# A change to a kernel

A Trainium2 kernel in raw Bass. Each change is traced through the code before it is run; then its result is given, and at the end why.

## The inputs

From the reference program:

~~~python
D_MODEL = 1024
BATCH = 1
SEQ = 1024
DEPTH = 1
DEC_BATCH = 8
DEC_SEQ = 4
PAST_LEN = 2048
PAGE_SIZE = 128
NORM_EPS = 1e-6
GDN_HEADS = 8
GDN_DK = 128
GDN_DV = 128
GDN_CONV = 4
GDN_CHUNK = 64
GDN_QK_WIDTH = GDN_HEADS * GDN_DK
GDN_WIDTH = GDN_HEADS * GDN_DV
GDN_CONV_DIM = 2 * GDN_QK_WIDTH + GDN_WIDTH
SWA_Q_HEADS = 16
SWA_KV_HEADS = 4
SWA_HEAD_DIM = 64
SWA_GROUP = SWA_Q_HEADS // SWA_KV_HEADS
SWA_WIDTH = SWA_Q_HEADS * SWA_HEAD_DIM
SWA_KV_WIDTH = SWA_KV_HEADS * SWA_HEAD_DIM
WINDOW = 128
IN_SIZES = (GDN_QK_WIDTH, GDN_QK_WIDTH, GDN_WIDTH, GDN_WIDTH, GDN_HEADS, GDN_HEADS, SWA_WIDTH, SWA_KV_WIDTH, SWA_KV_WIDTH, D_MODEL, D_MODEL)
IN_DIM = sum(IN_SIZES)
N_GROUPS = 4
EXPERTS_PER_GROUP = 8
N_EXPERTS = N_GROUPS * EXPERTS_PER_GROUP
TOP_K = 2
EXPERT_FF = 512
MOE_BLOCK = 128
kernel_name = 'hybrid_gdn_swa_sink_hmoe_step'
~~~

The reference program's inputs, by name, type and shape:

~~~text
x_prompt: float32 [1, 1024, 1024]
x_sample: float32 [8, 4, 1024]
state_gdn: float32 [1, 8, 8, 128, 128]
state_conv: float32 [1, 8, 3, 3072]
cache_k_win: float32 [1, 8, 128, 4, 64]
cache_v_win: float32 [1, 8, 128, 4, 64]
c_prompt: float32 [1, 1024]
c_sample: float32 [8, 1024]
w_ada: float32 [1, 1024, 6144]
b_ada: float32 [1, 6144]
g_mix_pre: float32 [1, 1024]
g_mix_post: float32 [1, 1024]
g_ffn_pre: float32 [1, 1024]
g_ffn_post: float32 [1, 1024]
w_in: float32 [1, 1024, 7696]
conv_w: float32 [1, 4, 3072]
a_log: float32 [1, 8]
dt_bias: float32 [1, 8]
gdn_norm: float32 [1, 128]
sinks: float32 [1, 16]
w_br_gdn: float32 [1, 1024, 1024]
w_br_swa: float32 [1, 1024, 1024]
w_out: float32 [1, 1024, 1024]
w_group: float32 [1, 1024, 4]
b_group: float32 [1, 4]
w_router: float32 [1, 1024, 32]
b_router: float32 [1, 32]
w_gate: float32 [1, 32, 1024, 512]
w_up: float32 [1, 32, 1024, 512]
w_down: float32 [1, 32, 512, 1024]
~~~

## The kernel

This version passes the check below. Parts that the changes do not touch are left out, as marked.

~~~python
from contextlib import ExitStack
import concourse.bass as bass
from concourse import mybir
ACT = mybir.ActivationFunctionType
ALU = mybir.AluOpType
AX_X = mybir.AxisListType.X
F32 = mybir.dt.float32
F32R = mybir.dt.float32r
I32 = mybir.dt.int32
U32 = mybir.dt.uint32
P = 128
D = 1024
KD = D // P
T = 1024
NB, TS = 8, 4
NS = NB * TS
NT = T // P
TA = T + NS
H, DK = 8, 128
CONV = 4
QH, KVH, DH = 16, 4, 64
GQ = QH // KVH
WIN = 128
NG, EG = 4, 8
NE = NG * EG
FF = 512
# ... lines 27 to 29 left out
CA = 4096
CQB = CA + 2 * H
# ... lines 32 to 39 left out
def kmajor(w):
    return w.rearrange("(k p) n -> p k n", p=P)
# ... lines 42 to 45 left out
class Kit:
    def __init__(self, nc, ctx):
        self.nc, self.ctx = nc, ctx
    def sb(self, name, shape, dt=F32):
        return self.ctx.enter_context(self.nc.sbuf_tensor(name, shape, dt))
    def sb_reused(self, name, shape):
        at = -(-self.nc.sbuf_base // 32) * 32
        raw = self.sb(name, shape)
        return raw, self.nc.alloc_sbuf_tensor_at(name + "_r", shape, F32R, offset=at)
    def psum(self, name, shape=(P, 512)):
        return self.ctx.enter_context(self.nc.psum_tensor(name, list(shape), F32))
    def sem(self, name):
        return self.ctx.enter_context(self.nc.semaphore(name))
# ... lines 59 to 100 left out
def front(nc, c, x_prompt, x_sample, c_prompt, c_sample, w_ada, b_ada, g_pre, w_in, a_log, dt_bias, conv_w, state_conv):
    R = 1 + NB
# ... lines 103 to 112 left out
    with ExitStack() as ctx:
# ... lines 114 to 117 left out
        brow, two = k.sb("ada_bias", [1, 6 * D]), k.sb("ada_two", [1, R])
# ... lines 119 to 130 left out
        B = [k.psum(f"fr_b{n}") for n in range(8)]
# ... lines 132 to 137 left out
        mul, modded, m_turned, m_ready = k.sem("mod_mul"), k.sem("mod_rows_out"), k.sem("mod_turned"), k.sem("mod_T_ready")
# ... lines 139 to 141 left out
        ab_mul, ab_copied, ab_turned, cleared = k.sem("ab_mul"), k.sem("ab_copied"), k.sem("ab_turned"), k.sem("ab_cleared")
        va, vb, vv, vp = k.sem("ab_act"), k.sem("ab_act2"), k.sem("ab_dve"), k.sem("ab_pe")
        src = kmajor(w_ada[0])
        xT = lambda n: B[4 + n // 2][:, (n % 2) * TG:(n % 2 + 1) * TG]
        with nc.Block() as block:
            @block.sync
            def _(sp):
                def load(n):
                    g, kk = divmod(n, KD)
                    sp.dma_start(w[n % RING][:], src[:, kk, g * GC:(g + 1) * GC]).then_inc(w_loaded[n % RING], 16)
# ... lines 152 to 372 left out
def delta_prompt(nc, c, w_in, gdn_norm, out_state):
# ... lines 374 to 380 left out
    with ExitStack() as ctx:
# ... lines 382 to 384 left out
        hh, hl = k.sb("gd_hh", [P, KD, TA], F32R), c.hT_r
# ... lines 386 to 393 left out
        S = k.sb("gd_S", [P, P])
        vn = k.sb("gd_vn", [P, P])
        grp = lambda n: [k.sb(f"gd_{n}{g}", [P, C4]) for g in range(2)]
        E, DT, qd, qkm, AT, Y, YT, T1, k2, kdt, vt = (grp(n) for n in (
            "E", "DT", "qd", "qkm", "AT", "Y", "YT", "T1", "k2", "kdt", "vt"))
        nwT = k2
        am = [[k.sb(f"gd_am{g}{b}", [P, C4]) for b in range(2)] for g in range(2)]
        kt = E
# ... lines 402 to 406 left out
        pv = k.psum("gd_pv")
        sem = k.sem
# ... lines 409 to 412 left out
        halo, staged, qk_taps, qk_proj, qk_evac, v_proj, v_evac, z_proj, z_evac = (sem("gd_" + n) for n in (
# ... lines 414 to 421 left out
        at_out, blocks_in, eyes, cleared, zeros_out, solving, solved, y_out = (sem("gd_" + n) for n in (
            "at_out", "blocks_in", "eyes", "cleared", "zeros_out", "solving", "solved", "y_out"))
        wt, nw, s_zero, vps, vns, sps, ss, o_sq, o_sum, o_log, o_root, o_gate, o_done, stored = (sem("gd_" + n) for n in (
# ... lines 425 to 443 left out
        with nc.Block() as block:
# ... lines 445 to 451 left out
            def _(sp):
                def load(t, j):
                    sp.dma_start(w[t][:], wsrc[:, :, bass.ds(j * P + (CQ, CK, CV, CZ)[t], P)]).then_inc(w_loaded[t], 16)
# ... lines 455 to 526 left out
            def _(act):
# ... lines 528 to 565 left out
                def body(i, nxt):
# ... lines 567 to 600 left out
                    for l in (4, 5, 6):
                        for g in range(2):
# ... lines 603 to 605 left out
                            else:
                                nc.scalar.activation(v4(T1[g][HP:P, :])[:, :, 0:HP], v4(X[g][0][HP:P, :])[:, :, 0:HP], ACT.Copy).then_inc(t1, 1)
                        if l == 4:
                            for g in range(2):
                                act.wait_ge(vturned, i * 2 + g + 1)
                                nc.scalar.activation(vt[g][:], pp[g][:], ACT.Copy, scale=0.5).then_inc(vts, 1)
# ... lines 612 to 615 left out
                    for g in range(2):
                        act.wait_ge(wt, i * 2 + g + 1)
                        nc.scalar.activation(nwT[g][:], pp[g][:], ACT.Copy, scale=-1.0).then_inc(nw, 1)
# ... lines 619 to 624 left out
                    for g in range(2):
                        act.wait_ge(sps, i * 8 + 4 * g + 4)
# ... lines 627 to 638 left out
                for n in range(KD):
                    nc.scalar.activation(hh[:, n, :], c.hT[:, n, :], ACT.Copy).then_inc(h_high, 1)
# ... lines 641 to 657 left out
            def _(dve):
                def conv(t, j, k0, k1):
                    out, n = (qk_conv, j * 8 + t * 4) if t < 2 else (v_conv, j * 4)
                    if k0 == 0:
# ... lines 662 to 664 left out
                        else:
                            dve.wait_ge(staged, j * 2 + 2)
                            dve.wait_ge(v_evac, j * 3 + 3)
                        nc.vector.tensor_scalar(y[t][:], pre[:, t, 0:T], tw[:, t, 0:1], None, ALU.mult).then_inc(out, 1)
                    for a in range(max(k0, 1), k1):
                        dve.wait_ge(out, n + a)
                        nc.vector.scalar_tensor_tensor(y[t][:], pre[:, t, a:a + T], tw[:, t, a:a + 1], y[t][:], ALU.mult, ALU.add).then_inc(out, 1)
# ... lines 672 to 679 left out
                def solve(i):
                    def step(ins, n):
                        ins.then_inc(solving, 1)
# ... lines 683 to 693 left out
                def body(i, nxt):
                    dve.wait_ge(stored, i * 16)
                    nc.vector.memset(S[:], 0.0).then_inc(s_zero, 1)
                    dve.wait_ge(z_tanh, i + 1)
                    nc.vector.scalar_tensor_tensor(z[:], th[2][:], 1.0, zraw[:], ALU.add, ALU.mult).then_inc(z_silu, 1)
                    dve.wait_ge(staged, i * 2 + 2)
# ... lines 700 to 712 left out
                    for g in range(2):
                        nc.vector.tensor_tensor(qd[g][:], y[0][:, g * C4:(g + 1) * C4], T1[g][:], ALU.mult).then_inc(qds, 1)
# ... lines 715 to 719 left out
                        nc.vector.tensor_tensor(qkm[g][:], X[g][1][:], DT[g][:], ALU.mult).then_inc(qds, 1)
# ... lines 721 to 731 left out
                    for l in (4, 5):
# ... lines 733 to 735 left out
                        for g in range(2):
                            dve.wait_ge(yturned, i * 4 + (l - 4) * 2 + g + 1)
                            nc.vector.tensor_copy(YT[g][:], X[g][1][:]).then_inc(yts, 1)
# ... lines 739 to 743 left out
                    for g in range(2):
# ... lines 745 to 747 left out
                        nc.vector.tensor_tensor(corner(YT[g]), corner(YT[g]), corner(X[g][1]), ALU.subtract).then_inc(yts, 1)
                    for ch in range(NT):
                        dve.wait_ge(vps, i * 8 + ch + 1)
                        nc.vector.tensor_scalar(vn[:], pv[:, 0:P], col(BETA, ch), None, ALU.mult).then_inc(vns, 1)
                        dve.wait_ge(sps, i * 8 + ch + 1)
                        nc.vector.scalar_tensor_tensor(S[:], S[:], col(GE, ch), pps[:, 0:P], ALU.mult, ALU.add).then_inc(ss, 1)
# ... lines 754 to 762 left out
                    for g in range(2):
# ... lines 764 to 768 left out
                        nc.vector.scalar_tensor_tensor(qd[g][:], E[g][:], 0.5, DT[g][:], ALU.mult, ALU.mult).then_inc(o_done, 1)
                low(0, 0)
                for n in range(KD):
                    dve.wait_ge(h_high, n + 1)
                    nc.vector.tensor_tensor(hl[:, n, :], c.hT[:, n, :], hh[:, n, :].bitcast(F32), ALU.subtract).then_inc(h_low, 1)
# ... lines 774 to 785 left out
            def _(pe):
# ... lines 787 to 831 left out
                def body(i, nxt):
                    pe.wait_ge(z_evac, i * 3 + 3)
                    pe.wait_ge(staged, i * 2 + 1)
# ... lines 835 to 872 left out
                    for l in (4, 5, 6):
# ... lines 874 to 898 left out
                        for g in range(2):
# ... lines 900 to 902 left out
                            if l < 6:
                                quad(X[g][0], YT[g], T1[g]).then_inc(p2, 1)
# ... lines 905 to 911 left out
                    for g in range(2):
# ... lines 913 to 915 left out
                        quad(pp[g], k2[g], YT[g]).then_inc(wt, 1)
# ... lines 917 to 921 left out
                    for ch in range(NT):
# ... lines 923 to 928 left out
                        nc.tensor.matmul(pv[:, 0:P], nwT[g][:, at], S[:], start=False, stop=True).then_inc(vps, 1)
                        nc.tensor.matmul(X[g][0][:, at], S[:], qd[g][:, at], start=True, stop=False)
                        if nxt:
                            z_unit(3 * ch, i + 1)
                        pe.wait_ge(vns, i * 8 + ch + 1)
                        nc.tensor.matmul(X[g][0][:, at], vn[:], qkm[g][:, at], start=False, stop=True)
                        nc.tensor.matmul(pps[:, 0:P], kdt[g][:, at], vn[:], start=True, stop=True).then_inc(sps, 1)
# ... lines 936 to 942 left out
                for n in range(KD):
                    pe.wait_ge(h_low, n + 1)
                    for u in range(3):
                        for v, (a, b) in enumerate(passes(0, n, slice(u * C3, (u + 1) * C3))):
                            last = nc.tensor.matmul((pps, pv, pp[0])[u][:, 0:C3], a, b, start=(n == 0 and v == 0), stop=(n == KD - 1 and v == 2))
# ... lines 948 to 954 left out
def conv_outputs(nc, c, w_in, out_p, out_s):
    NTL = 3 * H
    R = NB * (CONV - 1)
    with ExitStack() as ctx:
# ... lines 959 to 963 left out
        ps = [k.psum(f"co_s{n}") for n in range(6)]
        pp = k.psum("co_p")
        oa_loaded = k.sem("co_oa_loaded")
        packed, turned, out, stored = k.sem("co_packed"), k.sem("co_turned"), k.sem("co_out"), k.sem("co_stored")
        with nc.Block() as block:
# ... lines 969 to 987 left out
            def _(sp):
                sp.dma_start(c.wkv[:], kmajor(w_in[0])[:, :, CKB:CKB + 2 * KVH * DH]).then_inc(c.kv_loaded, 16)
                sp.dma_start(c.oaT[:, :, 0:T], c.oa_s.rearrange("h p t -> p h t")).then_inc(oa_loaded, 16)
# ... lines 991 to 994 left out
                sp.wait_ge(oa_loaded, 16)
def delta_sample(nc, c, gdn_norm, state_gdn, out_state):
    HS = H * NS
    with ExitStack() as ctx:
        k = Kit(nc, ctx)
        y = k.sb("ds_y", [P, 3 * H, NB, TS])
        tmp = k.sb("ds_tmp", [P, 3 * H, NB, TS])
        sq = k.sb("ds_sq", [P, 2 * HS])
        gn = k.sb("ds_gn", [P, 1])
        zt = k.sb("ds_zt", [P, HS])
        EG = k.sb("ds_EG", [P, HS])
        qd = k.sb("ds_qd", [P, HS])
        nwT = k.sb("ds_nwT", [P, HS])
# ... lines 1008 to 1046 stand in the diff
                def step(ins):
                    n[0] += 1
                    ins.then_inc(pools, 1)
                    pool.wait_ge(pools, n[0])
                step(nc.gpsimd.memset(bm[:], 1.0))
                step(nc.gpsimd.affine_select(out=bm[:], in_=bm[:], compare_op=ALU.is_ge, fill=0.0, base=0, pattern=[[-TS, NB], [1, NS]], channel_multiplier=0))
                step(nc.gpsimd.affine_select(out=bm[:], in_=bm[:], compare_op=ALU.is_ge, fill=0.0, base=TS - 1, pattern=[[TS, NB], [-1, NS]], channel_multiplier=0))
                step(nc.gpsimd.memset(cm[:], 1.0))
# ... lines 1055 to 1083 stand in the diff
                act.wait_ge(act_s, 4)
                nc.scalar.activation(sq[:], sq[:], ACT.Exp, scale=-0.5).then_inc(act_s, 1)
                act.wait_ge(pes, 2)
# ... lines 1087 to 1092 stand in the diff
                nc.scalar.activation(nwT[:], B[0][:, 0:HS], ACT.Copy, scale=-1.0).then_inc(act_s, 1)
                act.wait_ge(sps, 2 * H)
                nc.scalar.activation(osq[:], pO[:, 0:HS], ACT.Square).then_inc(act_s, 1)
                act.wait_ge(pes, 9)
                nc.scalar.activation(r[:], B[7][:, 0:HS], ACT.Ln, scale=1.0 / DK, bias=c.bias[:, 0:1]).then_inc(act_s, 1)
                act.wait_ge(act_s, 11)
                nc.scalar.activation(r[:], r[:], ACT.Exp, scale=-0.5).then_inc(act_s, 1)
            @block.vector
            def _(dve):
                n = [0]
                def step(ins):
                    n[0] += 1
                    ins.then_inc(vec, 1)
                    dve.wait_ge(vec, n[0])
                taps = c.taps[:].rearrange("p s h j -> p (s h) j")
                tap = lambda j: taps[:, :, j:j + 1].unsqueeze(3).to_broadcast([P, 3 * H, NB, TS])
# ... lines 1109 to 1121 left out
                step(nc.vector.tensor_tensor(qd[:], yf[:, 0:HS], EG[:], ALU.mult))
# ... lines 1123 to 1126 left out
                step(nc.vector.tensor_tensor(h3(AT[:]), h3(AT[:]), par(c.beta).to_broadcast([NS, H, NS]), ALU.mult))
                step(nc.vector.tensor_tensor(qkm[:], B[3][0:NS, 0:HS], DT[:], ALU.mult))
                step(nc.vector.tensor_tensor(h3(a0[:]), h3(AT[:]), m8(c.levels[:, 0]), ALU.mult))
                step(nc.vector.tensor_tensor(h3(a1[:]), h3(AT[:]), m8(c.levels[:, 1]), ALU.mult))
                step(nc.vector.tensor_tensor(h3(YT[:]), m8(c.ident[:]), h3(a0[:]), ALU.subtract))
                dve.wait_ge(kvT, 1)
                for m in range(2):
                    at = slice(m * 512, (m + 1) * 512)
                    step(nc.vector.tensor_copy(kt[:, at], B[4 + m][0:NS, :]))
                    step(nc.vector.tensor_scalar(vt[:, at], B[6 + m][0:NS, :], 0.5, None, ALU.mult))
                step(nc.vector.tensor_tensor(h3(k2[:]), h3(kt[:]), par(c.eg).to_broadcast([NS, H, P]), ALU.mult))
                step(nc.vector.tensor_tensor(h3(kdt[:]), h3(kt[:]), par(c.kd).to_broadcast([NS, H, P]), ALU.mult))
                dve.wait_ge(pes, 5)
# ... lines 1140 to 1157 stand in the diff
                dve.wait_ge(act_s, 12)
                step(nc.vector.scalar_tensor_tensor(c.oaT[:, :, T:TA], h3(o1[:]), 0.5, h3(r[:]), ALU.mult, ALU.mult))
            @block.tensor
            def _(pe):
                def heads(f):
                    for h in range(H):
                        last = f(h, slice(h * NS, (h + 1) * NS))
                    last.then_inc(pes, 1)
# ... lines 1166 to 1185 stand in the diff
                        last = nc.tensor.transpose(B[4 + 2 * s + h // 4][0:NS, (h % 4) * P:(h % 4 + 1) * P], yf[:, at:at + NS], c.ident[:])
# ... lines 1187 to 1217 stand in the diff
    KV = KVH * DH
    with ExitStack() as ctx:
# ... lines 1220 to 1235 stand in the diff
                    at = slice(s * TS, (s + 1) * TS)
                    sp.dma_start(outs[8][0, s, WIN - TS:WIN].rearrange("w h d -> w (h d)"), c.ks[at, 0:KV]).then_inc(stored, 16)
                    sp.dma_start(outs[9][0, s, WIN - TS:WIN].rearrange("w h d -> w (h d)"), c.ks[at, KV:2 * KV]).then_inc(stored, 16)
                sp.wait_ge(stored, 16 * (2 + 2 * NB))
                sp.wait_ge(old, 32)
            @block.gpsimd
            def _(pool):
# ... lines 1243 to 1272 stand in the diff
    SCALE = DH ** -0.5
    with ExitStack() as ctx:
        k = Kit(nc, ctx)
        wq = [k.sb(f"wp_wq{u}", [P, KD, GQ * DH]) for u in range(2)]
        wk = [k.sb(f"wp_wk{u}", [P, KD, 2 * DH]) for u in range(2)]
        qT = k.sb("wp_qT", [P, 2, T])
        kT = k.sb("wp_kT", [P, WIN + T])
        vh = k.sb("wp_vh", [P, NT + 1, DH])
        mask = k.sb("wp_mask", [P, 2, W2])
        nsink = k.sb("wp_nsink", [P, QH])
        nsh = k.sb("wp_nsh", [P, GQ])
        s = [k.sb(f"wp_s{b}", [P, GQ, W2]) for b in range(2)]
        pt = [[k.sb(f"wp_pt{b}{m}", [P, C4]) for m in range(2)] for b in range(2)]
        mx, nm, es, sm, den, rd = ([k.sb(f"wp_{n}{b}", [P, GQ]) for b in range(2)] for n in ("mx", "nm", "es", "sm", "den", "rd"))
        pv, pj = k.psum("wp_values"), k.psum("wp_proj_psum")
        sc = [[k.psum(f"wp_s{b}{m}_psum") for m in range(2)] for b in range(2)]
        tp = [k.psum(f"wp_t{m}") for m in range(2)]
        w_loaded = [k.sem(f"wp_w_loaded{u}") for u in range(2)]
        sk_loaded, made, staged, proj, evacs = (k.sem("wp_" + n) for n in ("sk_loaded", "made", "staged", "proj", "evac"))
        scored, masked, maxed, negged, sunk, exped, es_done, denned, recip, normed, turned, t_act, t_dve, pvs, outs_, nsk = (k.sem("wp_" + n) for n in (
            "scored", "masked", "maxed", "negged", "sunk", "exped", "es_done", "denned", "recip", "normed", "turned", "t_act", "t_dve", "pv", "out", "nsk"))
        src = kmajor(w_in[0])
        PROJ = 6
        def heads(eng, body):
            with eng.Fori(0, KVH - 1) as i:
                body(i, True)
            body(KVH - 1, False)
        with nc.Block() as block:
            @block.sync
            def _(sp):
                sp.dma_start(nsink[:], sinks.to_broadcast([P, QH])).then_inc(sk_loaded, 16)
                def load(u, j):
                    sp.dma_start(wq[u][:], src[:, :, bass.ds(j * GQ * DH + CQB, GQ * DH)]).then_inc(w_loaded[u], 16)
                    for m in range(2):
                        sp.dma_start(wk[u][:, :, m * DH:(m + 1) * DH], src[:, :, bass.ds(j * DH + CKB, DH)]).then_inc(w_loaded[u], 16)
                for u in range(2):
                    load(u, 0)
                with sp.Fori(0, KVH - 1) as i:
                    for u in range(2):
                        sp.wait_ge(proj, i * PROJ + 3 + 3 * u)
                        load(u, i + 1)
            @block.gpsimd
            def _(pool):
                steps = [nc.gpsimd.memset(kT[:, 0:WIN], 0.0), nc.gpsimd.memset(mask[:], 0.0)]
                n = 0
                for ins in steps:
                    n += 1
                    ins.then_inc(made, 1)
# ... lines 1321 to 1326 left out
                with pool.Fori(0, KVH) as i:
                    pool.wait_ge(outs_, i * NT)
                    nc.gpsimd.tensor_copy(vh[:], c.vtok[:, :, bass.ds(i * DH, DH)]).then_inc(staged, 1)
                    for q in range(NT):
# ... lines 1331 to 1333 left out
                        nc.gpsimd.tensor_tensor(s[b][:], s[b][:], rd[b][:].unsqueeze(2).to_broadcast([P, GQ, W2]), ALU.mult).then_inc(normed, 1)
            @block.scalar
            def _(act):
                def evac(n, t, u):
                    act.wait_ge(proj, n + 1)
                    dst = qT[:, t, u * C4:(u + 1) * C4] if t < 2 else kT[:, WIN + u * C4:WIN + (u + 1) * C4]
                    nc.scalar.activation(dst, pj[:], ACT.Copy).then_inc(evacs, 1)
                def body(i, nxt):
                    def ptcopy(q):
                        act.wait_ge(turned, i * NT + q + 1)
                        act.wait_ge(pvs, (i * NT + q - 1) if q >= 1 else i * NT)
                        nc.scalar.activation(pt[q % 2][0][:], tp[0][:], ACT.Copy).then_inc(t_act, 1)
# ... lines 1346 to 1365 left out
            def _(dve):
# ... lines 1367 to 1370 left out
                with dve.Fori(0, KVH) as i:
                    nc.vector.tensor_copy(nsh[:], nsink[:, bass.ds(i * GQ, GQ)]).then_inc(nsk, 1)
# ... lines 1373 to 1376 left out
                    def outcopy(q):
                        dve.wait_ge(pvs, i * NT + q + 1)
                        nc.vector.tensor_copy(c.obT[:, bass.ds(i * 2, 2), q * P:(q + 1) * P], pv[:, 0:2 * P].rearrange("p (t q) -> p t q", t=2)).then_inc(outs_, 1)
                    for q in range(NT):
# ... lines 1381 to 1384 left out
                        for m in range(2):
                            nc.vector.scalar_tensor_tensor(s[b][:].rearrange("p (t a) k -> p a t k", a=2)[:, m], sc[b][m][:].rearrange("p (g k) -> p g k", g=2), SCALE,
                                                           mask[:, min(q, 1), :].unsqueeze(1).to_broadcast([P, 2, W2]), ALU.mult, ALU.add).then_inc(masked, 1)
# ... lines 1388 to 1406 left out
            def _(pe):
# ... lines 1408 to 1415 left out
                def body(i, nxt):
# ... lines 1417 to 1431 left out
                    def values(q):
                        pe.wait_ge(t_act, i * NT + q + 1)
                        pe.wait_ge(t_dve, i * NT + q + 1)
                        pe.wait_ge(outs_, i * NT + q)
                        if q == 0:
                            pe.wait_ge(staged, i + 1)
                        for par in range(2):
                            for m in range(2):
                                last = nc.tensor.matmul(pv[par * DH:(par + 1) * DH, 0:2 * P], vh[:, q + m, :],
                                                        pt[q % 2][m][:].rearrange("p (t a q) -> p t a q", t=2, a=2)[:, :, par, :], start=(m == 0), stop=(m == 1))
                        last.then_inc(pvs, 1)
# ... lines 1443 to 1460 left out
def window_sample(nc, c, cache_k, cache_v, sinks):
    KV = KVH * DH
# ... lines 1463 to 1465 left out
    with ExitStack() as ctx:
# ... lines 1467 to 1481 left out
        B = [k.psum(f"ws_b{n}") for n in range(8)]
        loaded = [k.sem(f"ws_loaded{b}") for b in range(2)]
# ... lines 1484 to 1486 left out
        with nc.Block() as block:
            @block.sync
            def _(sp):
                with nc.allow_non_contiguous_dma(reason="16 sinks"):
                    sp.dma_start(sk[:], sinks.rearrange("a (n g) -> (a g) n", g=GQ)).then_inc(sk_loaded, 16)
                for b in range(2):
                    at = slice(b * HB, (b + 1) * HB)
                    sp.dma_start(kc[b][:], cache_k[0, at].rearrange("b w h d -> w b (h d)")).then_inc(loaded[b], 16)
                    sp.dma_start(vc[b][:], cache_v[0, at].rearrange("b w h d -> w b (h d)")).then_inc(loaded[b], 16)
            @block.gpsimd
            def _(pool):
                n = [0]
                def step(ins):
                    n[0] += 1
                    ins.then_inc(pools, 1)
# ... lines 1502 to 1515 left out
            def _(pe):
# ... lines 1517 to 1526 left out
                for b in range(2):
                    pe.wait_ge(loaded[b], 32)
# ... lines 1529 to 1557 left out
            def _(act):
                for b in range(2):
# ... lines 1560 to 1565 left out
                    nc.scalar.activation(ptc[:].rearrange("p h q -> p (h q)"), B[6][:], ACT.Copy).then_inc(acts, 1)
                    nc.scalar.activation(ptn[:].rearrange("p h q -> p (h q)"), B[7][0:NS, :], ACT.Copy).then_inc(acts, 1)
            @block.vector
            def _(dve):
                n = [0]
                def step(ins):
                    n[0] += 1
                    ins.then_inc(vec, 1)
# ... lines 1574 to 1604 left out
def merge(nc, c, w_in, w_br_gdn, w_br_swa):
    G = 3
    R = TA // G
    FT = D // P
    STEPS = G * FT
    with ExitStack() as ctx:
# ... lines 1611 to 1618 left out
        stored = [k.sem(f"mg_stored{b}") for b in range(2)]
        w_high, w_low, x_round, x_low, x_high, x_high_b, mul, tanhed, halved, added, cleared, padded = (k.sem("mg_" + n) for n in (
# ... lines 1621 to 1638 left out
        with nc.Block() as block:
            @block.sync
            def _(sp):
                def load(q, at):
                    src, c0 = sources[q]
                    sp.dma_start(wl[q][:], src[:, :, bass.ds(at + c0, P)]).then_inc(w_loaded[q], 16)
                def load_next(s, at):
                    for q in range(4):
                        sp.wait_ge(mul, s * 4 + (q + 1))
# ... lines 1648 to 1658 left out
            def _(pool):
                nc.gpsimd.memset(zero[:], 0.0).then_inc(cleared, 1)
                pool.wait_ge(cleared, 1)
                pool.dma_start(c_merged[:, :, TA:(NT + 1) * P], zero[:, 0:KD * (P - NS)].rearrange("p (k q) -> p k q", k=KD)).then_inc(padded, 16)
                pool.dma_start(c.yb[NE * P:NSLOT].rearrange("(b p) d -> p b d", p=P), zero[:].unsqueeze(1).to_broadcast([P, NOV, D])).then_inc(padded, 16)
# ... lines 1664 to 1772 left out
def out_project(nc, c, x_prompt, x_sample, w_out, g_post, g_pre, w_group, b_group, w_router, b_router):
    NL = NG + NE
    with ExitStack() as ctx:
# ... lines 1776 to 1784 left out
        x, hb, hT = ([k.sb(f"op_{n}{b}", [P, D]) for b in range(2)] for n in ("x", "h", "hT"))
# ... lines 1786 to 1794 left out
        cleared, mixed, squared, logged, rooted, us, x1s, vs, h2s, turned, t_act, t_dve, routed, l_out = (k.sem("op_" + n) for n in (
# ... lines 1796 to 1957 left out
def route(nc, c, w_gate, w_up, w_down):
    NT1 = NT + 1
    L = c.logits
    with ExitStack() as ctx:
# ... lines 1962 to 1965 left out
        E = k.sb("rt_E", [P, NT1, NE])
# ... lines 1967 to 2114 left out
def experts(nc, c, w_gate, w_up, w_down):
    with ExitStack() as ctx:
# ... lines 2117 to 2125 left out
        th, two, gu = (k.sb("ex_" + n, [P, FF]) for n in ("th", "two", "gu"))
# ... lines 2127 to 2130 left out
        x_loaded, stored = ([k.sem(f"ex_{n}{b}") for b in range(2)] for n in ("x_loaded", "stored"))
# ... lines 2132 to 2150 left out
        with nc.Block() as block:
            @block.sync
            def _(sp):
                def load(e, b, u):
                    sp.dma_start(unit_tile(wl[b][u], u), expert_unit(w_gate, w_up, w_down, u, e)).then_inc(w_loaded[b][u], 16)
# ... lines 2156 to 2334 left out
def overflow_experts(nc, c, g_post, w_gate, w_up, w_down):
    with ExitStack() as ctx:
# ... lines 2337 to 2342 left out
        th, two, gu, actT = (k.sb("ov_" + n, [P, FF]) for n in ("th", "two", "gu", "actT"))
# ... lines 2344 to 2346 left out
        w_loaded, x_loaded, stored, idxs, turned, t_act, t_dve, ups, tanhed, twos, prods, aturned, a_out, downed, y_act, y_dve = (k.sem("ov_" + n) for n in (
            "w_loaded", "x_loaded", "stored", "idx", "turned", "t_act", "t_dve", "up", "tanhed", "two", "prod", "aturned", "a_out", "downed", "y_act", "y_dve"))
# ... lines 2349 to 2435 left out
def combine(nc, c, y_prompt, y_sample):
    WAYS = 4
    N9 = NT + 1
    with ExitStack() as ctx:
# ... lines 2440 to 2445 left out
        loaded, stored = ([k.sem(f"cb_{n}{b}") for b in range(WAYS)] for n in ("loaded", "stored"))
# ... lines 2447 to 2562 left out
    c.ident, c.ones, c.upper, c.before = (k.sb(n, [P, P]) for n in ("ident", "ones", "upper", "before"))
# ... lines 2564 to 2581 left out
            c.hpar = k.sb("hpar", [P, 6, H, NT + 1])
# ... lines 2583 to 2595 left out
                c.vtok = kw.sb("vtok", [P, NT + 1, KVH * DH])
                kv = ExitStack()
                kw = Kit(nc, kv)
                c.wkv = kw.sb("wkv", [P, KD, 2 * KVH * DH])
# ... lines 2600 to 2603 left out
                c.ks = kw.sb("ks", [NS, 2 * KVH * DH])
                c.qs = kw.sb("qs", [NS, QH * DH])
# ... lines 2606 to 2639 left out
~~~

## The check

Each version is built for the chip and then run in the instruction-level simulator with its race detector on. The run must end, and the outputs must be finite and agree with the reference within bounds. A version can fail by a data race, a semaphore race, a deadlock, NaN or inf, wrong values, a read of memory that it has not written, or a refusal by the build. The simulator fills memory that was never written with NaN and refuses most reads of bytes that still belong to an earlier tile. The race detector takes semaphore waits and drains, with what follows from them, as order. Queue order serves between TensorE's matmuls and transposes, except in the row-tile case below; on another engine it does not order a compute instruction's write after an earlier compute instruction's read, whatever the distance. It also counts as data races, when nothing orders them, two engines on one PSUM bank and 32-partition quadrant, reads included; two matmuls from different row tiles of one tiling mode into one bank and quadrant; and two Pool instructions in which different Q7 cores both read or both write the same 16 partitions, the cores being counted from each operand's start partition. A wait on an engine's compute instruction covers its earlier compute instructions. Most reads of SBUF or PSUM bytes last written under another tensor's name are refused, padding included.

## Change 1, to the kernel above

~~~diff
--- before.py
+++ after.py
@@ -1008,39 +1008,48 @@
         bm = k.sb("ds_blockmask", [P, NB, NS])
         cm = k.sb("ds_colmask", [NS, NB])
         E, DT, AT, qkm, a0, a1, Y, YT, T1 = (k.sb(f"ds_{n}", [NS, HS]) for n in ("E", "DT", "AT", "qkm", "a0", "a1", "Y", "YT", "T1"))
-        kt, k2, kdt, vt = (k.sb(f"ds_{n}", [NS, H * P]) for n in ("kt", "k2", "kdt", "vt"))
+        kt, k2, vt = (k.sb(f"ds_{n}", [NS, H * P]) for n in ("kt", "k2", "vt"))
+        kdt = kt
         o1, r, osq = (k.sb(f"ds_{n}", [P, HS]) for n in ("o1", "r", "osq"))
-        S = [k.sb(f"ds_S{b}", [P, NB, P]) for b in range(2)]
+        WAYS = 4
+        VT = NT - 1
+        S = [k.sb(f"ds_S{b}", [P, NB, P]) for b in range(WAYS)]
         nwm = [k.sb(f"ds_nwm{b}", [P, NB, NS]) for b in range(2)]
-        yth = [k.sb(f"ds_yth{b}", [NS, NS]) for b in range(2)]
-        kdh = [k.sb(f"ds_kdh{b}", [NS, P]) for b in range(2)]
-        vth = [k.sb(f"ds_vth{b}", [NS, P]) for b in range(2)]
         vn = [k.sb(f"ds_vn{b}", [NS, P]) for b in range(2)]
         vnm = [k.sb(f"ds_vnm{b}", [NS, NB, P]) for b in range(2)]
         B = [k.psum(f"ds_b{n}") for n in range(8)]
         pv, pS, pO = [B[0], B[1]], [[B[2], B[3]], [B[4], B[5]]], B[6]
         gn_loaded, vec, act_s, pes, pools = k.sem("ds_gn_loaded"), k.sem("ds_dve"), k.sem("ds_act"), k.sem("ds_pe"), k.sem("ds_pool")
-        s_loaded = [k.sem(f"ds_s_loaded{b}") for b in range(2)]
+        s_loaded, s_stored = ([k.sem(f"ds_s_{n}{b}") for b in range(WAYS)] for n in ("loaded", "stored"))
         kvT = k.sem("ds_kv_turned")
-        staged, vps, vns, vms, sps, decayed, updated, stored = (k.sem("ds_" + n) for n in (
-            "staged", "vp", "vn", "vm", "sp", "decayed", "updated", "stored"))
+        staged, vps, vns, vms, sps, decayed, updated = (k.sem("ds_" + n) for n in (
+            "staged", "vp", "vn", "vm", "sp", "decayed", "updated"))
         v_mul, v_out = k.sem("ds_values_mul"), k.sem("ds_values_out")
+        VB = (4, 5, 6, 7, 4, 0, 1)
         yf = y[:].rearrange("p n b r -> p (n b r)")
         h3 = lambda ap, q=NS: ap.rearrange("p (h q) -> p h q", h=H)
         par = lambda ap: ap[0:NS, :, NT:NT + 1]
         m8 = lambda ap: ap[0:NS, 0:NS].unsqueeze(1).to_broadcast([NS, H, NS])
+        def pairs():
+            return [(i, [(2 * i + b, b, (2 * i + b) % WAYS, (2 * i + b) // WAYS) for b in range(2)]) for i in range(H // 2)]
         with nc.Block() as block:
             @block.sync
             def _(sp):
+                def load(h):
+                    sp.dma_start(S[h % WAYS][:], state_gdn[0, :, h].rearrange("s k v -> k s v")).then_inc(s_loaded[h % WAYS], 16)
+                for h in range(WAYS):
+                    load(h)
                 sp.dma_start(gn[:], gdn_norm.rearrange("a d -> d a")).then_inc(gn_loaded, 16)
-                with sp.Fori(0, H // 2) as i:
-                    for b in range(2):
-                        sp.wait_ge(stored, i * 32)
-                        sp.dma_start(S[b][:], state_gdn[0, :, bass.ds(i * 2 + b, 1)].rearrange("s a k v -> (a k) s v")).then_inc(s_loaded[b], 16)
-                    for b in range(2):
-                        sp.wait_ge(updated, i * 4 + b * 2 + 2)
-                        sp.dma_start(out_state[0, :, bass.ds(i * 2 + b, 1)].rearrange("s a k v -> (a k) s v"), S[b][:]).then_inc(stored, 16)
-                sp.wait_ge(stored, 16 * H)
+                for i, two in pairs():
+                    for h, b, w, u in two:
+                        sp.wait_ge(updated, 2 * h + 2)
+                        sp.dma_start(out_state[0, :, h].rearrange("s k v -> k s v"), S[w][:]).then_inc(s_stored[w], 16)
+                    for h, b, w, u in two:
+                        if h + WAYS < H:
+                            sp.wait_ge(s_stored[w], 16 * (u + 1))
+                            load(h + WAYS)
+                for w in range(WAYS):
+                    sp.wait_ge(s_stored[w], 16 * (H // WAYS))
             @block.gpsimd
             def _(pool):
                 n = [0]
@@ -1055,29 +1064,36 @@
                 step(nc.gpsimd.affine_select(out=cm[:], in_=cm[:], compare_op=ALU.is_ge, fill=0.0, base=0, pattern=[[-TS, NB]], channel_multiplier=1))
                 step(nc.gpsimd.affine_select(out=cm[:], in_=cm[:], compare_op=ALU.is_ge, fill=0.0, base=TS - 1, pattern=[[TS, NB]], channel_multiplier=-1))
                 pool.wait_ge(act_s, 9)
-                with pool.Fori(0, H // 2) as i:
-                    for b in range(2):
-                        hh = i * 2 + b
-                        pool.wait_ge(sps, i * 4)
-                        nc.gpsimd.tensor_tensor(nwm[b][:], bm[:], nwT[:, bass.ds(hh * NS, NS)].unsqueeze(1).to_broadcast([P, NB, NS]), ALU.mult).then_inc(staged, 1)
-                        nc.gpsimd.tensor_copy(yth[b][:], YT[:, bass.ds(hh * NS, NS)]).then_inc(staged, 1)
-                        nc.gpsimd.tensor_copy(kdh[b][:], kdt[:, bass.ds(hh * P, P)]).then_inc(staged, 1)
-                        nc.gpsimd.tensor_copy(vth[b][:], vt[:, bass.ds(hh * P, P)]).then_inc(staged, 1)
-                    for b in range(2):
-                        hh = i * 2 + b
+                def stage(i, two):
+                    for hh, b, w, u in two:
+                        if i:
+                            pool.wait_ge(vps, (i - 1) * 2 + b + 1)
+                        nc.gpsimd.tensor_tensor(nwm[b][:], bm[:], nwT[:, hh * NS:(hh + 1) * NS].unsqueeze(1).to_broadcast([P, NB, NS]), ALU.mult).then_inc(staged, 1)
+                def decay(i, two):
+                    for hh, b, w, u in two:
                         pool.wait_ge(sps, i * 4 + b * 2 + 2)
-                        nc.gpsimd.tensor_tensor(S[b][:], S[b][:], EG[:, bass.ds(hh * NS, NS)].rearrange("p (s r) -> p s r", r=TS)[:, :, TS - 1:TS].to_broadcast([P, NB, P]), ALU.mult).then_inc(decayed, 1)
+                        nc.gpsimd.tensor_tensor(S[w][:], S[w][:], EG[:, hh * NS:(hh + 1) * NS].rearrange("p (s r) -> p s r", r=TS)[:, :, TS - 1:TS].to_broadcast([P, NB, P]), ALU.mult).then_inc(decayed, 1)
+                groups = pairs()
+                stage(*groups[0])
+                for i, two in groups:
+                    if i + 1 < H // 2:
+                        stage(*groups[i + 1])
+                    decay(i, two)
             @block.scalar
             def _(act):
-                for t in range(NT - 1):
-                    act.wait_ge(v_mul, t + 1)
-                    nc.scalar.activation(c.vtok[:, t + 1, :], B[4 + t % 4][:, 0:KVH * DH], ACT.Copy).then_inc(v_out, 1)
+                def values(n):
+                    act.wait_ge(v_mul, n + 1)
+                    nc.scalar.activation(c.vtok[:, n + 1, :], B[VB[n]][:, 0:KVH * DH], ACT.Copy).then_inc(v_out, 1)
+                for t in range(2):
+                    values(t)
                 act.wait_ge(vec, 7)
                 nc.scalar.activation(tmp[:], y[:], ACT.Tanh, scale=0.5).then_inc(act_s, 1)
                 nc.scalar.activation(zt[:], c.zS[:], ACT.Tanh, scale=0.5).then_inc(act_s, 1)
                 nc.scalar.preload_act_table_set('natural_log_exp_and_others')
+                values(2)
                 act.wait_ge(vec, 8)
                 nc.scalar.activation(sq[:], yf[:, 0:2 * HS], ACT.Square).then_inc(act_s, 1)
+                values(3)
                 act.wait_ge(pes, 1)
                 nc.scalar.activation(sq[:, 0:HS], B[0][:, 0:HS], ACT.Ln, scale=float(DK), bias=c.bias[:, 2:3])
                 nc.scalar.activation(sq[:, HS:2 * HS], B[0][:, HS:2 * HS], ACT.Ln, bias=c.bias[:, 1:2]).then_inc(act_s, 1)
@@ -1087,6 +1103,8 @@
                 nc.scalar.activation(EG[:], B[1][:, 0:HS], ACT.Exp).then_inc(act_s, 1)
                 act.wait_ge(vec, 12)
                 nc.scalar.activation(DT[:], E[:], ACT.Exp).then_inc(act_s, 1)
+                for n in range(4, VT):
+                    values(n)
                 act.wait_ge(pes, 6)
                 nc.scalar.activation(T1[:], B[2][0:NS, 0:HS], ACT.Copy).then_inc(act_s, 1)
                 act.wait_ge(pes, 8)
@@ -1140,18 +1158,17 @@
                 step(nc.vector.tensor_tensor(h3(Y[:]), m8(c.ident[:]), h3(B[2][0:NS, 0:HS]), ALU.subtract))
                 dve.wait_ge(pes, 7)
                 step(nc.vector.tensor_tensor(YT[:], YT[:], B[3][0:NS, 0:HS], ALU.subtract))
-                with dve.Fori(0, H // 2) as i:
-                    for b in range(2):
-                        hh = i * 2 + b
-                        dve.wait_ge(vps, i * 2 + b + 1)
-                        nc.vector.tensor_scalar(vn[b][:], pv[b][0:NS, 0:P], c.hpar[0:NS, 2, bass.ds(hh, 1), NT:NT + 1].rearrange("p a t -> p (a t)"), None, ALU.mult).then_inc(vns, 1)
-                        dve.wait_ge(vns, i * 2 + b + 1)
+                for i, two in pairs():
+                    for hh, b, w, u in two:
+                        dve.wait_ge(vps, hh + 1)
+                        nc.vector.tensor_scalar(vn[b][:], pv[b][0:NS, 0:P], c.hpar[0:NS, 2, hh, NT:NT + 1], None, ALU.mult).then_inc(vns, 1)
+                        dve.wait_ge(vns, hh + 1)
                         nc.vector.tensor_tensor(vnm[b][:], vn[b][:].unsqueeze(1).to_broadcast([NS, NB, P]), cm[:].unsqueeze(2).to_broadcast([NS, NB, P]), ALU.mult).then_inc(vms, 1)
-                    for b in range(2):
-                        dve.wait_ge(decayed, i * 2 + b + 1)
+                    for hh, b, w, u in two:
+                        dve.wait_ge(decayed, hh + 1)
                         for m in range(2):
                             at = slice(m * 4, (m + 1) * 4)
-                            nc.vector.tensor_tensor(S[b][:, at, :], S[b][:, at, :], pS[b][m][:].rearrange("p (s v) -> p s v", s=4), ALU.add).then_inc(updated, 1)
+                            nc.vector.tensor_tensor(S[w][:, at, :], S[w][:, at, :], pS[b][m][:].rearrange("p (s v) -> p s v", s=4), ALU.add).then_inc(updated, 1)
                 dve.wait_ge(gn_loaded, 16)
                 dve.wait_ge(act_s, 10)
                 step(nc.vector.scalar_tensor_tensor(o1[:], pO[:, 0:HS], gn[:, 0:1], zt[:], ALU.mult, ALU.mult))
@@ -1166,20 +1183,22 @@
                 q = lambda h: yf[:, h * NS:(h + 1) * NS]
                 kk = lambda h: yf[:, HS + h * NS:HS + (h + 1) * NS]
                 pe.wait_ge(c.kv_loaded, 16)
-                for t in range(NT - 1):
-                    if t >= 4:
-                        pe.wait_ge(v_out, t - 3)
+                def values(t):
                     for n in range(KD):
-                        last = nc.tensor.matmul(B[4 + t % 4][:, 0:KVH * DH], c.hT[:, n, t * P:(t + 1) * P], c.wkv[:, n, KVH * DH:2 * KVH * DH],
+                        last = nc.tensor.matmul(B[VB[t]][:, 0:KVH * DH], c.hT[:, n, t * P:(t + 1) * P], c.wkv[:, n, KVH * DH:2 * KVH * DH],
                                                 start=(n == 0), stop=(n == KD - 1))
                     last.then_inc(v_mul, 1)
+                for t in range(4):
+                    values(t)
                 pe.wait_ge(act_s, 3)
                 nc.tensor.matmul(B[0][:], c.ones[:], sq[:], start=True, stop=True).then_inc(pes, 1)
                 heads(lambda h, at: nc.tensor.matmul(B[1][:, at], c.hpar[0:NS, 0, h, NT:NT + 1].to_broadcast([NS, P]), c.seq_upper[:], start=True, stop=True))
+                pe.wait_ge(v_out, 1)
+                values(4)
                 pe.wait_ge(vec, 10)
-                pe.wait_ge(v_out, NT - 1)
                 heads(lambda h, at: nc.tensor.matmul(B[2][0:NS, at], kk(h), kk(h), start=True, stop=True))
                 heads(lambda h, at: nc.tensor.matmul(B[3][0:NS, at], kk(h), q(h), start=True, stop=True))
+                pe.wait_ge(v_out, 5)
                 for s in range(2):
                     for h in range(H):
                         at = (s + 1) * HS + h * NS
@@ -1187,31 +1206,36 @@
                 last.then_inc(kvT, 1)
                 pe.wait_ge(vec, 20)
                 heads(lambda h, at: nc.tensor.matmul(B[2][0:NS, at], a0[:, at], c.ident[0:NS, 0:NS], start=True, stop=True))
+                for t in range(5, VT):
+                    values(t)
                 pe.wait_ge(vec, 27)
                 heads(lambda h, at: nc.tensor.matmul(B[2][0:NS, at], a1[:, at], Y[:, at], start=True, stop=True))
                 pe.wait_ge(act_s, 8)
                 heads(lambda h, at: nc.tensor.matmul(B[3][0:NS, at], T1[:, at], YT[:, at], start=True, stop=True))
                 pe.wait_ge(vec, 28)
+                pe.wait_ge(v_out, 6)
                 heads(lambda h, at: nc.tensor.matmul(B[0][:, at], k2[:, h * P:(h + 1) * P], YT[:, at], start=True, stop=True))
                 pe.wait_ge(act_s, 9)
-                with pe.Fori(0, H // 2) as i:
-                    for b in range(2):
-                        hh = i * 2 + b
-                        pe.wait_ge(staged, i * 8 + b * 4 + 4)
-                        pe.wait_ge(vns, i * 2)
-                        pe.wait_ge(s_loaded[b], i * 16 + 16)
+                pe.wait_ge(v_out, VT)
+                for i, two in pairs():
+                    for hh, b, w, u in two:
+                        pe.wait_ge(staged, hh + 1)
+                        if i:
+                            pe.wait_ge(vns, i * 2)
+                        pe.wait_ge(s_loaded[w], 16 * (u + 1))
                         for s in range(NB):
-                            nc.tensor.matmul(pv[b][0:NS, 0:P], nwm[b][:, s, :], S[b][:, s, :], start=(s == 0), stop=False)
-                        nc.tensor.matmul(pv[b][0:NS, 0:P], yth[b][:], vth[b][:], start=False, stop=True).then_inc(vps, 1)
-                    for b in range(2):
-                        hh = i * 2 + b
-                        pe.wait_ge(vms, i * 2 + b + 1)
-                        pe.wait_ge(updated, i * 4)
+                            nc.tensor.matmul(pv[b][0:NS, 0:P], nwm[b][:, s, :], S[w][:, s, :], start=(s == 0), stop=False)
+                        nc.tensor.matmul(pv[b][0:NS, 0:P], YT[:, hh * NS:(hh + 1) * NS], vt[:, hh * P:(hh + 1) * P], start=False, stop=True).then_inc(vps, 1)
+                    for hh, b, w, u in two:
+                        pe.wait_ge(vms, hh + 1)
+                        if i:
+                            pe.wait_ge(updated, i * 4)
                         for s in range(NB):
-                            nc.tensor.matmul(pO[:, bass.ds(hh * NS + s * TS, TS)], S[b][:, s, :], qd[:, bass.ds(hh * NS + s * TS, TS)], start=(s == 0), stop=False, skip_group_check=True)
-                        nc.tensor.matmul(pO[:, bass.ds(hh * NS, NS)], vn[b][:], qkm[:, bass.ds(hh * NS, NS)], start=False, stop=True, skip_group_check=True)
+                            at = slice(hh * NS + s * TS, hh * NS + (s + 1) * TS)
+                            nc.tensor.matmul(pO[:, at], S[w][:, s, :], qd[:, at], start=(s == 0), stop=False, skip_group_check=True)
+                        nc.tensor.matmul(pO[:, hh * NS:(hh + 1) * NS], vn[b][:], qkm[:, hh * NS:(hh + 1) * NS], start=False, stop=True, skip_group_check=True)
                         for m in range(2):
-                            nc.tensor.matmul(pS[b][m][:], kdh[b][:], vnm[b][:, m * 4:(m + 1) * 4, :].rearrange("p s v -> p (s v)"), start=True, stop=True).then_inc(sps, 1)
+                            nc.tensor.matmul(pS[b][m][:], kdt[:, hh * P:(hh + 1) * P], vnm[b][:, m * 4:(m + 1) * 4, :].rearrange("p s v -> p (s v)"), start=True, stop=True).then_inc(sps, 1)
                 pe.wait_ge(act_s, 10)
                 nc.tensor.matmul(B[7][:, 0:HS], c.ones[:], osq[:], start=True, stop=True).then_inc(pes, 1)
 def window_tokens(nc, c, w_in, cache_k, cache_v, outs):
@@ -1220,16 +1244,16 @@
         k = Kit(nc, ctx)
         wq = k.sb("wt_wq", [P, KD, QH * DH])
         klast = k.sb("wt_klast", [P, KV])
-        b = [k.psum(f"wt_b{n}") for n in range(4)]
+        b = [k.psum(f"wt_b{n}") for n in range(2)]
         q_loaded, mul, out, stored, old, cleared = (k.sem("wt_" + n) for n in ("q_loaded", "mul", "out", "stored", "old", "cleared"))
-        N = 4
         with nc.Block() as block:
             @block.sync
             def _(sp):
-                sp.dma_start(wq[:], kmajor(w_in[0])[:, :, CQB:CQB + QH * DH]).then_inc(q_loaded, 16)
+                for n in range(2):
+                    sp.dma_start(wq[:, 4 * n:4 * n + 4, :], kmajor(w_in[0])[:, 4 * n:4 * n + 4, CQB:CQB + QH * DH]).then_inc(q_loaded, 16)
                 for n, cache in ((8, cache_k), (9, cache_v)):
                     sp.dma_start(outs[n][0, :, 0:WIN - TS].rearrange("b w h d -> b w (h d)"), cache[0, :, TS:WIN].rearrange("b w h d -> b w (h d)")).then_inc(old, 16)
-                sp.wait_ge(out, N)
+                sp.wait_ge(out, 2)
                 sp.dma_start(outs[4][0, 0].rearrange("w h d -> w (h d)"), klast[:]).then_inc(stored, 16)
                 sp.dma_start(outs[5][0, 0].rearrange("w h d -> w (h d)"), c.vtok[:, NT, :]).then_inc(stored, 16)
                 for s in range(NB):
@@ -1243,30 +1267,25 @@
                 nc.gpsimd.memset(c.vtok[:, 0, :], 0.0).then_inc(cleared, 1)
             @block.tensor
             def _(pe):
-                for t in range(N):
-                    if t == 2:
-                        pe.wait_ge(q_loaded, 16)
-                    for n in range(KD):
-                        if t == 0:
-                            ins = (b[t][:], c.hT[:, n, T - P:T], c.wkv[:, n, :])
-                        elif t == 1:
-                            ins = (b[t][0:NS, :], c.hT[:, n, T:TA], c.wkv[:, n, :])
-                        else:
-                            ins = (b[t][0:NS, :], c.hT[:, n, T:TA], wq[:, n, (t - 2) * 512:(t - 1) * 512])
-                        last = nc.tensor.matmul(*ins, start=(n == 0), stop=(n == KD - 1))
-                    last.then_inc(mul, 1)
+                for n in range(KD):
+                    last = nc.tensor.matmul(b[0][:], c.hT[:, n, T - P:T], c.wkv[:, n, :], start=(n == 0), stop=(n == KD - 1))
+                last.then_inc(mul, 1)
+                for n in range(KD):
+                    if n % 4 == 0:
+                        pe.wait_ge(q_loaded, 16 * (n // 4 + 1))
+                    for m in range(3):
+                        a = c.wkv[:, n, :] if m == 0 else wq[:, n, (m - 1) * 512:m * 512]
+                        last = nc.tensor.matmul(b[1][32 * m:32 * m + NS, :], c.hT[:, n, T:TA], a, start=(n == 0), stop=(n == KD - 1))
+                last.then_inc(mul, 1)
             @block.vector
             def _(dve):
-                for t in range(N):
-                    dve.wait_ge(mul, t + 1)
-                    if t == 0:
-                        nc.vector.tensor_copy(klast[:], b[t][:, 0:KV])
-                        ins = nc.vector.tensor_copy(c.vtok[:, NT, :], b[t][:, KV:2 * KV])
-                    elif t == 1:
-                        ins = nc.vector.tensor_copy(c.ks[:], b[t][0:NS, :])
-                    else:
-                        ins = nc.vector.tensor_copy(c.qs[:, (t - 2) * 512:(t - 1) * 512], b[t][0:NS, :])
-                    ins.then_inc(out, 1)
+                dve.wait_ge(mul, 1)
+                nc.vector.tensor_copy(klast[:], b[0][:, 0:KV])
+                nc.vector.tensor_copy(c.vtok[:, NT, :], b[0][:, KV:2 * KV]).then_inc(out, 1)
+                dve.wait_ge(mul, 2)
+                nc.vector.tensor_copy(c.ks[:], b[1][0:NS, :]).then_inc(out, 1)
+                for m in range(2):
+                    nc.vector.tensor_copy(c.qs[:, m * 512:(m + 1) * 512], b[1][32 * (m + 1):32 * (m + 1) + NS, :])
 def window_prompt(nc, c, w_in, sinks):
     C4 = 4 * P
     W2 = 2 * WIN
~~~

### Trace

1. The hunks, in order.
   - delta_sample allocation: `kdt = kt`; `S` grows from 2 to 4 buffers; `yth`, `kdh`, `vth` go; `s_stored` is per buffer; `VB = (4, 5, 6, 7, 4, 0, 1)` names the values banks.
   - sync: the `Fori` is unrolled, with 4 loads up front, then stores and reloads by way `w`.
   - Pool: `stage` writes only `nwm[b]` and runs one group ahead; `decay` works on `S[w]`.
   - scalar: the seven `values` copies are spread out. Vector: unrolled, `S[w]`.
   - tensor: values spread over B4–B7, B4, B0, B1; operands are taken straight from `YT`, `vt`, `kdt`.
   - window_tokens: 2 PSUM banks instead of 4; `wq` comes by two DMAs on `q_loaded`; three matmul groups at partitions 0, 32, 64 of `b[1]`; the vector copies are rewritten.

2. Space. `S` adds two tiles of 8·128·4 = 4096 bytes, +8192. `kdt` gives back 4096; `yth`, `kdh`, `vth` give back 2·(128+512+512) = 2304. The net is +1792 bytes per partition, which is small, and no total can be formed from the printed lines. PSUM stays at 8 banks in delta_sample and falls to 2 in window_tokens.

3. Does `kdt = kt` destroy something? `k2 = kt*eg` is a `step`, which waits on its own increment, and `kdt = kt*kd` comes next as an elementwise in-place product. PE reads `kdt` only in the head loop, after `pe.wait_ge(vec, 28)`; the kdt step is number 26, counting from 20 at the first `YT` (four copies, k2, kdt). The same wait covers `vt` and the second `YT` (28), so the removed staging copies need no replacement. No other use of `kt` is printed.

4. Values banks.
   - t=4 goes to B4 after `pe.wait_ge(v_out, 1)`, so the copy of value 0 has finished.
   - The transposes go to B4–B7 after `v_out` 5, so values 0–4 are out.
   - t=5 goes to B0 after `vec` 20. B0's readers are the two `Ln` activations; `yf` is normalised from them before `qd`, and `qd` also uses `EG`, which is read from B1. The precise DVE waits are in lines left out (1109–1126), but these data dependences put both before step 20.
   - The k2 heads go to B0 after `v_out` 6, and pv[1] = B1 is used after `v_out` 7. Both match the VB entries.

5. Does the new placement of the copies deadlock? ACT reaches `values(4)` after DT (needs `vec` 12) and waits `v_mul` 5, which PE posts before `vec` 10. PE then waits `v_out` 5, posts kvT, and waits `vec` 20, which precedes DVE's `dve.wait_ge(kvT, 1)`. PE then posts pes 5 and `v_mul` 6 and 7. ACT copies 5 and 6 and then waits pes 6, which needs `vec` 27, which needs pes 5 and kvT. The chain is acyclic.

6. Pool against PE in the head loop.
   - Pool order is stage0, stage1, decay0, stage2, decay1, stage3, decay2, decay3. stage1 waits `vps` 1 and 2, meaning PE has finished reading `nwm[0]` and `nwm[1]` for heads 0 and 1.
   - PE group 1 needs `staged` 3 and 4, `vns` 2, and S[2], S[3], which are preloaded. Group 2 needs `s_loaded[0]` ≥ 32: load(4) follows `s_stored[0]` ≥ 16, which follows `updated` 2, which follows decay0, which follows `vps` 2. That closes.
   - stage3 needs `vps` 5 and 6, from group 2, whose S tiles depend on decay0 only. No cycle.

7. Are the buffers in that loop reused safely? `vn[b]` in group i is written after `vps` 2i+b+1; PE issued that matmul after the previous group's `vn` and `vnm` reads, and the check lets a wait cover an engine's earlier instructions. pS is overwritten after `updated` i·4. Pool's decay of `S[w]` follows `sps`, posted after the last PE read of `S[w]`. DVE's add follows `decayed`, and the store follows `updated` 2h+2.
   For the last head, h=7, w=3, u=1: load 32, `updated` 16, final wait `s_stored[3]` ≥ 32 = 16·(8//4).

8. Could two DMAs on one `s_loaded[w]` be in flight together? load(h+4) is issued only after the store of head h, which follows PE's wait at 16. The same holds for `s_stored[w]`: the second store comes after the wait at 16. One transfer is in flight per semaphore, so every threshold is met by one set of increments.

9. window_tokens, tensor outputs. `b[1][32 * m:32 * m + NS, :]` covers rows 0–31, 32–63 and 64–95, with contraction 128 and N = 512, one bank. The three interleaved groups lie in different quadrants, and the Trainium skill's PSUM page makes a zero region bank × quadrant, so each `start` clears only its own. These are column tiles, not row tiles. Whether the group check accepts the interleaving is not visible.

10. window_tokens, vector. Increments of `out` are vtok (1) and ks (2); `sp.wait_ge(out, 2)` covers klast as well, as an earlier instruction of the engine. The `qs` copies read b[1] after `mul` 2, and no printed line of this block reads `qs`.

11. window_tokens, `q_loaded`. SP issues back to back:
   `for n in range(2): sp.dma_start(wq[:, 4 * n:4 * n + 4, :], ...).then_inc(q_loaded, 16)`.
   No wait stands between the two, so both are in flight. PE does, at n=0, `pe.wait_ge(q_loaded, 16)`, and at n=4 `wait_ge(q_loaded, 32)`. Does 16 mean that the first half has landed?
   Each DMA adds +1 per SDMA engine as that engine's share lands, and the 16 engines finish independently. A count of 16 can therefore be, for instance, 12 from the first DMA and 4 from the second. The Trainium skill's DMA page describes exactly this: with two DMAs in flight on one semaphore, the lower wait can pass before the earlier one has fully landed. Being on one queue does not repair it, since completion is not FIFO per issuing engine.
   The matmuls for n = 0..3 with m = 1, 2 then read `wq[:, n, ...]`, with nothing that singles out the first DMA's increments. The wait at 32 is sound, since only both together reach it. The previous single transfer had one source for 16.

12. Weighing. Steps 2 to 8 find delta_sample's new ordering closed. Step 11 leaves a wait for 16 that increments from two unordered DMAs can meet, which is the check's definition of a semaphore race and does not depend on timing for a detector that follows order. A wrong or unwritten read of `wq` would be its consequence, but the ambiguous wait is met first. The interleaved groups in step 9 are the smaller doubt. The forecast is a semaphore race on `q_loaded`.

Verdict before the run: it fails with a semaphore race (chance of passing: 8 in 100).

### Result

The version failed with a semaphore race.

~~~text
SemaphoreRace: PE (I-3900) waits for semaphore $148 wt_q_loaded >= 16, which can be met by SP (I-3861) (incremented it to 16) and also by SP (I-3862) (incremented it to 32): on hardware the wait may pass after either.
~~~

## Trying a fix

Step 11 found it. SP's I-3861 and I-3862 are the two `wq` loads; PE's I-3900 is the n=0 wait for `wt_q_loaded` >= 16, which increments of either can help to meet. Each half needs its own semaphore, waited at 16; that keeps the change's early start on the first half.

~~~diff
--- before.py
+++ after.py
@@ -1246,10 +1246,11 @@
         klast = k.sb("wt_klast", [P, KV])
         b = [k.psum(f"wt_b{n}") for n in range(2)]
-        q_loaded, mul, out, stored, old, cleared = (k.sem("wt_" + n) for n in ("q_loaded", "mul", "out", "stored", "old", "cleared"))
+        q_loaded = [k.sem(f"wt_q_loaded{n}") for n in range(2)]
+        mul, out, stored, old, cleared = (k.sem("wt_" + n) for n in ("mul", "out", "stored", "old", "cleared"))
         with nc.Block() as block:
             @block.sync
             def _(sp):
                 for n in range(2):
-                    sp.dma_start(wq[:, 4 * n:4 * n + 4, :], kmajor(w_in[0])[:, 4 * n:4 * n + 4, CQB:CQB + QH * DH]).then_inc(q_loaded, 16)
+                    sp.dma_start(wq[:, 4 * n:4 * n + 4, :], kmajor(w_in[0])[:, 4 * n:4 * n + 4, CQB:CQB + QH * DH]).then_inc(q_loaded[n], 16)
                 for n, cache in ((8, cache_k), (9, cache_v)):
                     sp.dma_start(outs[n][0, :, 0:WIN - TS].rearrange("b w h d -> b w (h d)"), cache[0, :, TS:WIN].rearrange("b w h d -> b w (h d)")).then_inc(old, 16)
@@ -1273,5 +1274,5 @@
                 for n in range(KD):
                     if n % 4 == 0:
-                        pe.wait_ge(q_loaded, 16 * (n // 4 + 1))
+                        pe.wait_ge(q_loaded[n // 4], 16)
                     for m in range(3):
                         a = c.wkv[:, n, :] if m == 0 else wq[:, n, (m - 1) * 512:m * 512]
~~~

Each semaphore now has one DMA as its only source, so 16 means that this half of `wq` has landed before n=0 or n=4 reads it. One more semaphore is held, a small cost. The other shared pair, `old`, is waited only at its full 32. The remaining doubt is a fault hidden behind this one, above all the three interleaved groups in `b[1]`; their separate quadrants speak for a pass. Chance of passing: 86 in 100.

The patched version passed the check.

The run confirms that one semaphore per half ends the race and that the interleaved groups in `b[1]` pass the check; the patched version was not run on a chip. The patch cures the fault: each 16 now has one source. It adds no order between the two loads, keeps the split and gives up one more semaphore. Besides `old`, `stored` is shared too, by 18 transfers, and is likewise waited only at its full count. No other printed place needs mending.

## Why change 1 failed

The rule is the one step 11 takes from the Trainium skill's DMA page: completion is not FIFO per issuing engine, so where nothing orders two transfers in flight on one semaphore, a count below their total does not prove that a given one of them has landed. Before the change, one transfer of the whole `wq` had one wait at 16, so 16 meant that transfer.

A chip can be harmed: the page reports stale partitions on trn2. Here the matmuls of n = 0 to 3 could read `wq` before it lands (not run).

The trace in hindsight. The forecast before the change's run was right. Step 11 decided it, by noting that both transfers are in flight and that 16 has two sources.

The counts of steps 2, 3 and 7 recompute: +1792 bytes, `kdt` at step 26, `updated` 16 and `s_stored[3]` 32 for head 7.

Step 4 rests partly on left-out lines for the B0 and B1 readers, and says so. Step 9 left open whether the group check accepts the three interleaved groups in `b[1]`. The patched version keeps those lines and passes, so the doubt is settled for the build and the simulator, not for the chip.

To carry over. When one DMA is split into pieces so that compute can start on the first, check whether increments of a later piece can help to meet an intermediate wait on a shared semaphore. If they can, give each piece its own semaphore. Pieces may share one that is waited only at the full count of them all, and a later piece may share it where its increments are ordered after the wait or after the increments that the wait counts.
